# A change to a kernel

A Trainium2 kernel in Tile for eight cores. Each change is traced through the code before it is run; then its result is given, and at the end why.

## The inputs

From the reference program:

~~~python
D_MODEL = 2048
BATCH = 1
SEQ = 256
DEPTH = 1
HEAD_DIM = 128
N_HEADS_DIL = 8
N_HEADS_FOX = 8
D_DIL = N_HEADS_DIL * HEAD_DIM
D_FOX = N_HEADS_FOX * HEAD_DIM
DIL_PATTERNS = ((128, 1), (512, 4), (2048, 16))
MAX_WINDOW = 2048
Q_BLOCK = 128
ROPE_THETA = 500000.0
ROPE_DIM = HEAD_DIM // 4
D_FF = 5632
NORM_EPS = 1e-6
IN_SPLITS = (D_DIL, D_DIL, D_DIL, D_FOX, D_FOX, D_FOX, N_HEADS_FOX, D_MODEL, D_MODEL)
IN_COLS = sum(IN_SPLITS)
kernel_name = "hybrid_dilated_fox_gated_macaron"
_drawn_inputs = setup_float32
def setup_float32(seed: int = 0) -> dict:
    key = jax.random.key(0)
    ks = jax.random.split(key, 20)
    f32 = jnp.float32
    def w(k, shape, fan_in):
        return jax.random.normal(k, shape, f32) * fan_in ** -0.5
    def gain(k):
        return 1.0 + 0.02 * jax.random.normal(k, (DEPTH, D_MODEL), f32)
    return {
        "x": jax.random.normal(ks[0], (BATCH, SEQ, D_MODEL), f32),
        "ffn1_norm": gain(ks[1]),
        "ffn1_w_gate": w(ks[2], (DEPTH, D_MODEL, D_FF), D_MODEL),
        "ffn1_w_up": w(ks[3], (DEPTH, D_MODEL, D_FF), D_MODEL),
        "ffn1_w_down": w(ks[4], (DEPTH, D_FF, D_MODEL), D_FF),
        "mix_norm": gain(ks[5]),
        "w_in": w(ks[6], (DEPTH, D_MODEL, IN_COLS), D_MODEL),
        "b_forget": 4.0 + jax.random.normal(ks[7], (DEPTH, N_HEADS_FOX), f32),
        "b_gate_dil": 0.02 * jax.random.normal(ks[8], (DEPTH, D_MODEL), f32),
        "b_gate_fox": 0.02 * jax.random.normal(ks[9], (DEPTH, D_MODEL), f32),
        "w_proj_dil": w(ks[10], (DEPTH, D_DIL, D_MODEL), D_DIL),
        "w_proj_fox": w(ks[11], (DEPTH, D_FOX, D_MODEL), D_FOX),
        "w_out": w(ks[12], (DEPTH, D_MODEL, D_MODEL), D_MODEL),
        "ffn2_norm": gain(ks[13]),
        "ffn2_w_gate": w(ks[14], (DEPTH, D_MODEL, D_FF), D_MODEL),
        "ffn2_w_up": w(ks[15], (DEPTH, D_MODEL, D_FF), D_MODEL),
        "ffn2_w_down": w(ks[16], (DEPTH, D_FF, D_MODEL), D_FF),
        "final_norm": 1.0 + 0.02 * jax.random.normal(ks[17], (D_MODEL,), f32),
    }
def setup_float32(seed=0):
    import zlib
    import numpy as np
    out = dict(_drawn_inputs(seed))
    spreads = {}
    factors = {'ffn1_norm': 6.193,
     'mix_norm': 8.0,
     'b_gate_dil': 49.476,
     'b_gate_fox': 47.422,
     'ffn2_norm': 7.144,
     'final_norm': 7.996}
    for name, (base, spread) in spreads.items():
        noise = np.random.default_rng([zlib.crc32(name.encode()), seed]).standard_normal(out[name].shape)
        drawn = base * np.exp(spread * noise) if base else spread * noise
        out[name] = __import__('jax').numpy.asarray(drawn.astype(out[name].dtype))
    for name, factor in factors.items():
        out[name] = (out[name] * factor).astype(out[name].dtype)
    return out
def setup_inputs():
    return {k: jnp.asarray(v).astype(jnp.bfloat16) for k, v in setup_float32(0).items()}
~~~

## The kernel

This version passes the check below. Parts that the changes do not touch are left out, as marked.

~~~python
import contextlib
import numpy as np
import ml_dtypes
from concourse import mybir
import concourse.bass as bass
AX = ("core_a", "core_b", "hbm")
ACTF = mybir.ActivationFunctionType
ALU = mybir.AluOpType
ENG = mybir.EngineType
D = 2048
EPS = 1e-6
def input_shard_spec():
    col3 = (None, None, AX)
    return {
        "ffn1_w_gate": col3, "ffn1_w_up": col3, "ffn1_w_down": (None, AX, None),
        "ffn2_w_gate": col3, "ffn2_w_up": col3, "ffn2_w_down": (None, AX, None),
        "w_proj_dil": col3, "w_proj_fox": col3, "w_out": col3,
        "mix_norm": (None, AX), "ffn2_norm": (None, AX),
        "b_gate_dil": (None, AX), "b_gate_fox": (None, AX),
    }
def _tables():
    pos = np.arange(256, dtype=np.float32)
# ... lines 23 to 25 left out
    rope = np.zeros((2, 2, 32, 256), np.float32)
# ... lines 27 to 30 left out
    rope[1, 0] = 1.0
# ... lines 32 to 45 left out
    for ty in range(2):
# ... lines 47 to 49 left out
    ident = np.eye(128, dtype=np.float32)
    u = np.triu(np.ones((128, 128), np.float32))
    u0 = np.concatenate([u, np.ones((128, 128), np.float32)], axis=1)
    shift = np.zeros((128, 240), np.float32)
    same = np.zeros((128, 128), np.float32)
    for i in range(128):
        shift[i, 112 + i % 16] = 1.0
        same[i, i % 16::16] = 1.0
    cb = np.concatenate([rot, u0, shift, same], axis=1)
    sel = np.zeros((8, 128, 4), np.float32)
    for c in range(8):
        sel[c, 0::16, 0] = 1.0
        sel[c, 1 + 2 * (c % 4)::16, 1] = 1.0
        sel[c, 2 + 2 * (c % 4)::16, 2] = 1.0
    return rope, tab, cb.astype(ml_dtypes.bfloat16), ident.astype(ml_dtypes.bfloat16), sel
def kernel(tc, ins, outs):
    nc = tc.nc
    bf, f16, f32 = mybir.dt.bfloat16, mybir.dt.float16, mybir.dt.float32
    rope_n, tab_n, cb_n, id_n, sel_n = _tables()
    rope_d = nc.inline_tensor(rope_n)
# ... lines 70 to 73 left out
    BC = [(b, c) for b in range(2) for c in range(2)]
    SH = 1.0 / 64.0
    with contextlib.ExitStack() as st:
# ... lines 77 to 79 left out
        def psum(dt=f32):
            return pp.tile([128, 512 if dt == f32 else 1024], dt, name="b", tag="b")
        def T(shape, dt, name, **k):
            return pool.tile(shape, dt, name=name, **k)
        def W(shape, dt, name, **k):
            return work.tile(shape, dt, name=name, **{"tag": name, **k})
        ra = {bc: T([128, 8, 128], bf, "ra%d%d" % bc) for bc in BC}
        rx_t = T([128, 4, 8, 128], bf, "rx_t")
        rx = {(b, c): rx_t[:, 2 * b + c] for b, c in BC}
        fin = [rx_t[:, 2 * b:2 * b + 2].rearrange("p a r f -> p (a r f)") for b in range(2)]
        xr = [T([128, 256], f32, f"xr{b}") for b in range(2)]
        ry = {bc: T([128, 8, 128], bf, "ry%d%d" % bc) for bc in BC}
# ... lines 92 to 94 left out
        free_sems = list(cc.sems)
        def exchange(dst, src, **pat):
            sem = free_sems.pop()
            inc = cc.remote_dma_broadcast_einops(dst, src, remote_sem=sem, **pat)
            cc.wait_inc(sem, inc, acquire=[dst])
        def a2a(dst, src):
            exchange(dst, src, rearrange="R p S f -> S p R f")
        def ag(dst, src):
            exchange(dst, src, repeat="R p f -> S p R f")
        st.enter_context(tc.manual_schedule())
        mm = nc.tensor.matmul
        act = nc.scalar.activation
        stt = nc.vector.scalar_tensor_tensor
# ... lines 108 to 110 left out
        mhalf = T([128, 2], f32, "mhalf")
# ... lines 112 to 123 left out
        hT = {"ffn1": h_t[:].bitcast(f16), "ffn2": h_t[:]}
        queue = []
        sync_dep = mybir.DependencyInfo(mybir.DependencyClass.Sync, mybir.DependencyReason.DATA)
        def wdma(out, in_, limit=1 << 20):
            d = nc.sync.dma_start(out=out, in_=in_)
            n = 2
            for e in out.shape:
                n *= e
            if limit:
                tot = n
                for p, pn_ in reversed(queue):
                    tot += pn_
                    if tot > limit:
                        tc.add_manual_dep(d.ins, p.ins.name, sync_dep, reason="bounded queue")
                        break
            queue.append((d, n))
        x_t = T([128, 2, D], bf, "x_t", tag="wg0")
        xsrc = ins["x"][0].rearrange("(b p) d -> p b d", p=128)
        def load_x(q):
            wdma(x_t[:, :, q * 512:(q + 1) * 512], xsrc[:, :, q * 512:(q + 1) * 512], limit=0)
        def gu_tile(pfx):
            return T([128, 16, 1408], bf, pfx + "gu", tag="gu")
        def load_gu(t, pfx, lo, hi):
            for nm, a, b, at in (("gate", 0, 448, 0), ("up", 0, 384, 1024), ("up", 384, 704, 448), ("gate", 448, 704, 768)):
                wdma(t[:, lo:hi, at:at + b - a], ins[f"{pfx}_w_{nm}"][0].rearrange("(k p) f -> p k f", p=128)[:, lo:hi, a:b], limit=(5 << 18) if pfx == "ffn2" else (3 << 20) if lo else 0)
        def gcol(i):
            return i * 128 if i < 3 else 768 + (i - 3) * 128
        def ucol(i):
            return 1024 + i * 128 if i < 3 else 512 + (i - 3) * 128
        def wd_tile(pfx):
            t = T([128, 5, D], bf, pfx + "wd", tag="wd")
            return t, [t[:, k, :] for k in range(5)] + [wdt[:]]
        def load_wd(t, pfx, lo, hi, limit=5 << 18):
            src = ins[pfx + "_w_down"][0]
            wdma(t[:, 0:3, lo:hi], src[0:384, lo:hi].rearrange("(k p) f -> p k f", p=128), limit)
            wdma(t[:, 3:5, lo:hi], src[448:704, lo:hi].rearrange("(k p) f -> p k f", p=128), limit)
            wdma(wdt[0:64, lo:hi], src[384:448, lo:hi], limit)
        load_x(0)
        ident = T([128, 128], bf, "ident")
        nc.scalar.dma_start(out=ident[:], in_=id_d[:])
        ga1 = T([16, 128], bf, "ga1")
        nc.scalar.dma_start(out=ga1[:], in_=ins["ffn1_norm"][0].rearrange("(a b) -> a b", b=128))
        gu1 = gu_tile("ffn1")
        for q in range(8):
            load_gu(gu1, "ffn1", 2 * q, 2 * q + 2)
            if q < 3:
                load_x(q + 1)
        wd1, wd1k = wd_tile("ffn1")
        load_wd(wd1, "ffn1", 0, 1024, 3 << 20)
        load_wd(wd1, "ffn1", 1024, 2048, 3 << 20)
        cbt = T([128, 752], bf, "cbt")
        nc.sync.dma_start(out=cbt[:], in_=cb_d[:])
        rotm, u0, shift, same = cbt[:, 0:128], cbt[:, 128:384], cbt[:, 384:624], cbt[:, 624:752]
        pid = nc.sync.partition_id()
        ty = pid // 4
        hp = pid % 4
        xo_t = T([128, 2, 256], bf, "xo_t")
        nc.sync.dma_start(out=xo_t[:], in_=ins["x"][0, :, bass.ds(pid * 256, 256)].rearrange("(b p) d -> p b d", p=128))
        w_in = ins["w_in"][0]
        nc.sync.dma_start(out=l_wf[:, :, 1:9], in_=w_in[bass.ds(pid * 256, 256), 6144:6152].rearrange("(c p) f -> p c f", p=128))
        wqkv = []
        for j in range(3):
            t = T([128, 16, 256], bf, f"wqkv{j}", tag=f"wqkv{j}")
            for hf in range(4):
                wdma(t[:, hf * 4:(hf + 1) * 4, :],
                     w_in[hf * 512:(hf + 1) * 512, bass.ds(ty * 3072 + hp * 256 + j * 1024, 256)].rearrange("(k p) f -> p k f", p=128), 3 << 18)
            wqkv.append(t)
            if j == 0:
                sel_t = T([128, 4], f32, "sel_t")
                nc.sync.dma_start(out=sel_t[:], in_=sel_d[bass.ds(pid, 1), :, :].rearrange("o p t -> p (o t)"))
            if j == 1:
                rope_t = T([32, 2, 256], f32, "rope_t")
                nc.sync.dma_start(out=rope_t[:], in_=rope_d[bass.ds(ty, 1), :, :, :].rearrange("o c p t -> p (o c) t"))
                tab_t = T([128, 385], f32, "tab_t")
                nc.sync.dma_start(out=tab_t[:], in_=tab_d[bass.ds(ty, 1), :, :].rearrange("o p t -> p (o t)"))
                bfb = T([128, 2], bf, "bfb")
                nc.sync.dma_start(out=bfb[:], in_=ins["b_forget"][:, bass.ds(hp * 2, 2)].to_broadcast([128, 2]))
        def bc(ap, n):
            return ap.rearrange("p (o t) -> p o t", o=1).to_broadcast([ap.shape[0], n, ap.shape[1]])
        xT = T([128, 16, 256], f16, "xT", tag="wg1")
        junk = T([128, D], bf, "junk", tag="snd0")
        ssq = T([128, 2, 4], f32, "ssq")
        dg = T([128, 2, 128], f16, "dg")
        g1c = T([128, 16], f32, "g1c")
        gt = T([128, 8], f32, "gt")
        hb = T([128, 4], f32, "hb")
        est = T([128, 2], f32, "est")
        rt = T([128, 2], f32, "rt")
        identf = T([128, 128], f32, "identf")
        def x_sq(q):
            v = [x_t[:, b, q * 512:(q + 1) * 512] for b in range(2)]
            act(junk[:, 0:512], v[1], ACTF.Square, accum_out=ssq[:, 1, q:q + 1])
            nc.vector.tensor_tensor_reduce(junk[:, 512:1024], v[0], v[0], 1.0, 0.0, ALU.mult, ALU.add, ssq[:, 0, q:q + 1])
        def x_trans(q):
            for half in range(2):
                tp = psum()
                k0 = 4 * q + 2 * half
                for kk in range(2):
                    for b in range(2):
                        mm(tp[:, (kk * 2 + b) * 128:(kk * 2 + b + 1) * 128], x_t[:, b, (k0 + kk) * 128:(k0 + kk + 1) * 128], dg[:, b, :], start=True, stop=True)
                if half:
                    for kk in range(2):
                        act(xT[:, k0 + kk, :], tp[:, kk * 256:(kk + 1) * 256], ACTF.Copy, scale=g1c[:, k0 + kk:k0 + kk + 1])
                else:
                    nc.vector.tensor_tensor(xT[:, k0:k0 + 2, :], tp[:].rearrange("p (k t) -> p k t", k=2),
                                            g1c[:, k0:k0 + 2].rearrange("p (k o) -> p k o", o=1).to_broadcast([128, 2, 256]), ALU.mult)
        gps = psum(bf)
        nc.tensor.transpose(gps[:, 0:16], ga1[:], ident[0:16, 0:16])
        x_sq(0)
        nc.vector.tensor_scalar(est[:], ssq[:, :, 0], 1.0 / 512, EPS, ALU.mult, ALU.add)
        nc.gpsimd.tensor_tensor(est[:], est[:], mhalf[:], ALU.pow)
        nc.vector.tensor_copy(g1c[:], gps[:, 0:16])
        for b in range(2):
            nc.vector.tensor_scalar(dg[:, b, :], ident[:], est[:, b:b + 1], None, ALU.mult)
        x_trans(0)
        ga2 = T([8, 128], bf, "ga2")
        for i, nm in enumerate(("mix_norm", "ffn2_norm", "b_gate_dil", "b_gate_fox")):
            nc.gpsimd.dma_start(out=ga2[2 * i:2 * i + 2, :], in_=ins[nm][0].rearrange("(a b) -> a b", b=128))
        def rstat_full():
            nc.vector.tensor_reduce(rt[:], ssq[:], mybir.AxisListType.X, ALU.add)
            nc.vector.tensor_scalar(rt[:], rt[:], 1.0 / D, EPS, ALU.mult, ALU.add)
            nc.gpsimd.tensor_tensor(rt[:], rt[:], mhalf[:], ALU.pow)
            nc.gpsimd.tensor_copy(identf[:], ident[:])
            e16 = T([128, 2], f16, "e16")
            nc.vector.tensor_copy(e16[:], est[:])
            rr = T([128, 2, 2], f32, "rr")
            nc.vector.tensor_copy(rr[:, 0, :], e16[:])
            nc.vector.reciprocal(rr[:, 0, :], rr[:, 0, :])
            nc.vector.tensor_tensor(rr[:, 0, :], rr[:, 0, :], rt[:], ALU.mult)
            nc.vector.tensor_scalar(rr[:, 1, :], rt[:], 1.0, SH, ALU.min, ALU.mult)
            imt = T([128, 2], f32, "imt")
            nc.vector.reciprocal(imt[:], rr[:, 1, :])
            dgf = W([128, 4, 128], f32, "dgf", tag="big", bufs=3)
            for i in range(4):
                nc.vector.tensor_scalar(dgf[:, i, :], identf[:], rr[:, i // 2, i % 2:i % 2 + 1], None, ALU.mult)
            return dgf, imt
        def rstat_bc(dgf):
            rp = psum()
            mm(rp[:], one_f[:], dgf[:].rearrange("p b t -> p (b t)"), start=True, stop=True)
            rb_ = T([128, 512], f32, "rrb_rmb")
            nc.vector.tensor_copy(rb_[:], rp[:])
            return rb_[:, 0:256], rb_[:, 256:512]
# ... lines 266 to 272 left out
        def glu1_out(h, zu, s):
            stt(h, zu[:, 1, :], SH, s[:], ALU.mult, ALU.mult)
        def glu1_mixed(bank):
            zu = W([64, 2, 256], f32, "zu1", tag="big", bufs=3)
            nc.vector.tensor_tensor(zu[:, 0, :], bank[0:64, 0:256], rrb[0:64, :], ALU.mult)
            nc.vector.tensor_tensor(zu[:, 1, :], bank[64:128, 0:256], rrb[64:128, :], ALU.mult)
            s = W([64, 256], f32, "sl")
            act(s[:], zu[:, 0, :], ACTF.Silu)
            return hT["ffn1"][0:64, 5, :], zu, s
        def view(ap, dt):
            return ap if dt == bf else ap.bitcast(dt)
        KD = (0, 1, 2, 5, 3, 4)
        snds = {}
        def down1(b, c, g):
            if g == 0 and c == 0:
                snds[b] = T([128, 2, 8, 128], f16, f"snd{b}", tag=f"snd{b}")
            ps = psum()
            for ri in range(4):
                m = (g * 4 + ri) * 2 + c
                for k in KD:
                    mm(ps[:, ri * 128:(ri + 1) * 128], wd1k[k][:, m * 128:(m + 1) * 128], hT["ffn1"][:, k, b * 128:(b + 1) * 128], start=(k == 0), stop=(k == 4))
            o = snds[b][:, c, g * 4:g * 4 + 4, :].rearrange("p a f -> p (a f)")
            if g:
                nc.vector.tensor_copy(o, ps[:])
                a2a(view(ra[b, c][:], f16), snds[b][:, c])
            else:
                act(o, ps[:], ACTF.Copy)
        def reduce_x(src, mul, xin, xout):
            rs = W([128, 128], f32, "rs")
            nc.vector.tensor_reduce(rs[:], src.rearrange("p s f -> p f s"), mybir.AxisListType.X, ALU.add)
            stt(xout, rs[:], mul, xin, ALU.mult, ALU.add)
        sqs = {}
        def square(xs, b, c):
            if c == 0:
                sqs[b] = W([128, 2, 128], bf, "sq")
            act(sqs[b][:, c, :], xs, ACTF.Square)
        def stats(b, stage, xg=None):
            ps = psum()
            for c in range(2):
                mm(ps[:, 0:128], l_one[:], sqs[b][:, c, :], start=(c == 0), stop=(c == 1 and xg is None))
            if xg is not None:
                for c in range(2):
                    mm(ps[:, 0:128], l_wf[:, c, :], xg[b, c][:], start=False, stop=(c == 1))
            ss = W([16, 128], f32, "ss")
            nc.vector.tensor_copy(ss[:], ps[0:16, 0:128])
            exchange(st_r[stage][b][:], ss[:], repeat="R p f -> S (R p) f")
        def rtok(stage, b, name, inv=None):
            ps = psum()
            mm(ps[:, 0:4], st_r[stage][b][:], sel_t[:], start=True, stop=True)
            t = W([128, 1], f32, "rtv")
            nc.vector.tensor_scalar(t[:], ps[:, 0:1], 1.0 / D, EPS, ALU.mult, ALU.add)
            r = T([128, 1], f32, name)
            nc.gpsimd.tensor_tensor(r[:], t[:], mhalf[:, 0:1], ALU.pow)
            if inv is not None:
                nc.vector.tensor_tensor(r[:], r[:], inv, ALU.mult)
            return r, ps
        def rdiag(rt_):
            dgr = W([128, 128], f32, "dgr")
            nc.vector.tensor_scalar(dgr[:], identf[:], rt_[:], None, ALU.mult)
            return dgr
        def rbc(dgr, name):
            ps = psum()
            mm(ps[:, 0:128], one_f[:], dgr[:], start=True, stop=True)
            r = T([128, 128], f32, name)
            nc.vector.tensor_copy(r[:], ps[:, 0:128])
            return r
        banks = [psum() for _ in range(5)]
        mb = psum()
        def gu1_mixed(ks):
            for k in ks:
                mm(mb[:, 0:256], gu1[:, k, 384:512], xT[:, k, :], start=(k == 0), stop=(k == 15))
        def gu1_pair(i, ks):
            for j, col in enumerate((gcol(i), ucol(i))):
                for k in ks:
                    mm(banks[i][:, j * 256:(j + 1) * 256], gu1[:, k, col:col + 128], xT[:, k, :],
                       start=(k == 0 and j == 0), stop=(k == 15), skip_group_check=True)
        def gu1_all(ks):
            gu1_mixed(ks)
            for i in range(5):
                gu1_pair(i, ks)
# ... lines 353 to 372 left out
        act(warm[:], warm[:], ACTF.Exp)
        xres = T([128, 2, 2, 128], f32, "xres", tag="xres_x2")
        tp = psum(bf)
        for b in range(2):
            for c in range(2):
                nc.tensor.transpose(tp[:, (b * 2 + c) * 128:(b * 2 + c + 1) * 128], xo_t[:, b, c * 128:(c + 1) * 128], ident[:])
        nc.vector.tensor_copy(xres[:].rearrange("p b c t -> p (b c t)"), tp[:, 0:512])
        x1 = T([128, 2, 2, 128], f32, "x1")
        xg = {}
        def x1_piece(b, c):
            reduce_x(view(ra[b, c][:], f16), 0.5 / SH, xres[:, b, c, :], x1[:, b, c, :])
            xg[b, c] = T([128, 128], f16, "xg%d%d" % (b, c), tag="xg%d%d" % (b, c))
            stt(xg[b, c][:], x1[:, b, c, :], gt[:, c:c + 1], rmb[:, b * 128:(b + 1) * 128], ALU.mult, ALU.mult)
            ag(view(rx[b, c], f16), xg[b, c][:])
            square(x1[:, b, c, :], b, c)
        down1(0, 0, 0)
        down1(0, 1, 0)
        down1(0, 0, 1)
        down1(0, 1, 1)
        down1(1, 0, 0)
        x1_piece(0, 0)
        down1(1, 0, 1)
        x1_piece(0, 1)
        down1(1, 1, 0)
        down1(1, 1, 1)
        stats(0, 0, xg)
        x1_piece(1, 0)
        wg = []
        for j in range(2):
            t = T([128, 16, 256], bf, f"wg{j}", tag=f"wg{j}")
            for hf in range(4):
                wdma(t[:, hf * 4:(hf + 1) * 4, :],
                     w_in[hf * 512:(hf + 1) * 512, bass.ds(pid * 256 + 6152 + j * 2048, 256)].rearrange("(k p) f -> p k f", p=128), 3 << 18)
            wg.append(t)
        wp = []
        for j, nm in enumerate(("w_proj_dil", "w_proj_fox")):
            t = T([128, 8, 256], bf, f"wp{j}", tag=f"snd{j}")
            wdma(t[:], ins[nm][0].rearrange("(k p) f -> p k f", p=128))
            wp.append(t)
        gu2 = gu_tile("ffn2")
        for q in range(4):
            load_gu(gu2, "ffn2", 4 * q, 4 * q + 4)
        x1_piece(1, 1)
        def chunks(t, b, dt=bf):
            return [view(t[b, c][:], dt)[:, R, :] for c in range(2) for R in range(8)]
        KO = [2 * R + c for c in range(2) for R in range(8)]
        qk = T([128, 4, 256], f16, "qk")
        v = T([128, 2, 256], bf, "v")
        scale = 128 ** -0.5
        lu = [T([128, 2, 128 * (2 - b)], f32, f"lu{b}") for b in range(2)]
        mc = [T([128, 2, 128 * (b + 1)], f32, f"mc{b}") for b in range(2)]
        rb, rtk, fl, psq = {}, {}, {}, {}
        def qk_mm(b, js):
            xc = chunks(rx, b, f16)
            if b not in psq:
                psq[b] = psum()
            for j in js:
                for k in range(16):
                    mm(psq[b][:, j * 128:(j + 1) * 128], wqkv[j // 2][:, KO[k], (j % 2) * 128:(j % 2 + 1) * 128], xc[k], start=(k == 0), stop=(k == 15))
        def r_mm(b):
            rtk[b], fl[b] = rtok(0, b, f"rmk{b}", imt[:, b:b + 1])
        def r_bc(b):
            rb[b] = rbc(rdiag(rtk[b]), f"rm{b}")
        z = T([128, 2, 2], f32, "fz")
        az = T([128, 2, 2], f32, "faz")
        def forget_a():
            for b in range(2):
                stt(z[:, b, :], fl[b][:, 1:3], rtk[b][:], bfb[:], ALU.mult, ALU.add)
            stt(az[:], z[:], -1.0, z[:], ALU.mult, ALU.max)
            act(az[:], az[:], ACTF.Exp, scale=-1.0)
            act(az[:], az[:], ACTF.Ln, bias=1.0)
        def forget_b():
            nc.vector.tensor_scalar(z[:], z[:], 0.0, None, ALU.min)
            nc.vector.tensor_tensor(z[:], az[:], z[:], ALU.subtract)
            nc.vector.tensor_scalar(z[:], z[:], tab_t[:, 0:1], None, ALU.mult)
            for b in range(2):
                for h in range(2):
                    nc.vector.tensor_scalar(lu[b][:, h, :], u0[:, 0:128 * (2 - b)], z[:, b, h:h + 1], None, ALU.mult)
        def qk_evac(b):
            tok = slice(b * 128, (b + 1) * 128)
            stt(qk[:, 0:2, tok], psq[b][:, 0:256].rearrange("p (a t) -> p a t", t=128), scale, bc(rb[b][:], 2), ALU.mult, ALU.mult)
            nc.vector.tensor_tensor(qk[:, 2:4, tok], psq[b][:, 256:512].rearrange("p (a t) -> p a t", t=128), bc(rb[b][:], 2), ALU.mult)
        def v_mm(b):
            xc = chunks(rx, b, f16)
            psv = psum()
            for k in range(16):
                mm(psv[:, 0:256], xc[k], wqkv[2][:, KO[k], :], start=(k == 0), stop=(k == 15))
            act(v[:, b, :], psv[:, 0:256], ACTF.Copy, scale=rtk[b][:])
        def rope(b):
            tok = slice(b * 128, (b + 1) * 128)
            psr = psum()
            mm(psr[:], rotm, qk[:, :, tok], start=True, stop=True)
            tq = W([32, 4, 128], f32, "tq", tag="big", bufs=3)
            nc.gpsimd.tensor_tensor(tq[:], qk[0:32, :, tok], bc(rope_t[:, 0, tok], 4), ALU.mult)
            tr = W([32, 4, 128], f32, "tr", tag="big", bufs=3)
            nc.vector.tensor_tensor(tr[:], psr[0:32, :].rearrange("p (a t) -> p a t", t=128), bc(rope_t[:, 1, tok], 4), ALU.mult)
            nc.vector.tensor_tensor(qk[0:32, :, tok], tq[:], tr[:], ALU.add)
        def bias():
            psc = psum()
            for h in range(2):
                mm(psc[:, h * 256 + 128:(h + 1) * 256], one_f[:], lu[0][:, h, 128:256], start=True, stop=False)
                mm(psc[:, h * 256 + 128:(h + 1) * 256], one_f[:], lu[1][:, h, :], start=False, stop=True)
                mm(psc[:, h * 256:h * 256 + 128], one_f[:], lu[0][:, h, 0:128], start=True, stop=True)
            pv = psc[:].rearrange("p (h t) -> p h t", h=2)
            for b in range(2):
                w = 128 * (b + 1)
                nc.vector.tensor_tensor(mc[b][:], pv[:, :, 0:w], bc(tab_t[:, 1 + 128 * b:1 + 128 * b + w], 2), ALU.add)
        pn = {}
        smx = {}
        def scores(b):
            w = 128 * (b + 1)
            ps = psum()
            for h in range(2):
                mm(ps[:, h * w:(h + 1) * w], qk[:, h, b * 128:(b + 1) * 128], qk[:, 2 + h, 0:w], start=True, stop=True)
            smx[b] = []
            for h in range(2):
                sc = W([128, w], f32, "sc%d" % b)
                nm = W([128, 1], f32, "nm")
                nc.vector.tensor_tensor_reduce(sc[:], ps[:, h * w:(h + 1) * w], mc[b][:, h, :], -1.0, 3.0e38, ALU.add, ALU.min, nm[:])
                den = W([128, 1], f32, "den%d" % b)
                act(sc[:], sc[:], ACTF.Exp, bias=nm[:], scale=-1.0, accum_out=den[:])
                smx[b].append((sc, den))
        def softmax(b):
            for h in range(2):
                sc, den = smx[b][h]
                rd = W([128, 1], f32, "rd")
                nc.vector.reciprocal(rd[:], den[:])
                pb = W([128, 128 * (b + 1)], bf, f"pb{b}")
                nc.vector.tensor_scalar(pb[:], sc[:], rd[:], None, ALU.mult)
                pn[b, h] = pb
        pts = {}
        def att_t(b):
            w = 128 * (b + 1)
            pst = psum(bf)
            for h in range(2):
                for kb in range(b + 1):
                    nc.tensor.transpose(pst[:, h * w + kb * 128:h * w + (kb + 1) * 128], pn[b, h][:, kb * 128:(kb + 1) * 128], ident[:])
            pts[b] = W([128, 512], bf, "pt")
            nc.vector.tensor_copy(pts[b][:, 0:w], pst[:, 0:w])
            act(pts[b][:, w:2 * w], pst[:, w:2 * w], ACTF.Copy)
        def att_v(b):
            w = 128 * (b + 1)
            psy = psum()
            for h in range(2):
                for kb in range(b + 1):
                    mm(psy[:, h * 128:(h + 1) * 128], v[:, kb, h * 128:(h + 1) * 128], pts[b][:, h * w + kb * 128:h * w + (kb + 1) * 128], start=(kb == 0), stop=(kb == b))
            for h in range(2):
                ys = T([128, 128], bf, "ys%d%d" % (b, h))
                if h:
                    act(ys[:], psy[:, 128:256], ACTF.Copy)
                else:
                    nc.vector.tensor_copy(ys[:], psy[:, 0:128])
                ag(ry[b, h][:], ys[:])
        th = [T([128, 4, 128], f16, f"th{b}") for b in range(2)]
        psg = {}
        def gates(b, j):
            if j == 0:
                psg[b] = psum()
            xc = chunks(rx, b, f16)
            for k in range(16):
                mm(psg[b][:, j * 128:(j + 1) * 128], wg[j // 2][:, KO[k], (j % 2) * 128:(j % 2 + 1) * 128], xc[k], start=(k == 0), stop=(k == 15))
        def gates_fin(b):
            gz = W([128, 4, 128], f32, "gz", tag="big", bufs=3)
            nc.vector.tensor_tensor(gz[:], psg[b][:].rearrange("p (a t) -> p a t", t=128), bc(rb[b][:], 4), ALU.mult)
            for j in range(4):
                act(th[b][:, j, :], gz[:, j, :], ACTF.Tanh, bias=hb[:, j:j + 1], scale=0.5)
        def proj(b):
            ps = psum()
            t = W([128, 4, 128], f32, "mt", tag="big", bufs=3)
            for c in range(2):
                for br in range(2):
                    o = (c * 2 + br) * 128
                    for h in range(2):
                        for R in range(4):
                            mm(ps[:, o:o + 128], wp[br][:, 2 * R + h, c * 128:(c + 1) * 128], ry[b, h][:, 4 * br + R, :], start=(h == 0 and R == 0), stop=(h == 1 and R == 3))
                stt(t[:, 2 * c:2 * c + 2, :], th[b][:].rearrange("p (r c) t -> p c r t", c=2)[:, c], 1.0,
                    ps[:, c * 256:(c + 1) * 256].rearrange("p (r t) -> p r t", r=2), ALU.add, ALU.mult)
                ms = T([128, 128], bf, "ms%d%d" % (b, c))
                nc.vector.tensor_tensor(ms[:], t[:, 2 * c, :], t[:, 2 * c + 1, :], ALU.add)
                ag(ra[b, c][:], ms[:])
        def wout(b):
            mcx = chunks(ra, b)
            for c in range(2):
                ps = psum()
                for k in range(16):
                    mm(ps[:, 0:128], wo[:, KO[k], c * 128:(c + 1) * 128], mcx[k], start=(k == 0), stop=(k == 15))
                stt(x2[:, b, c, :], ps[:, 0:128], 0.5, x1[:, b, c, :], ALU.mult, ALU.add)
                t = T([128, 128], bf, "xh%d%d" % (b, c), tag="xg%d%d" % (b, c))
                act(t[:], x2[:, b, c, :], ACTF.Copy, scale=gt[:, 2 + c:3 + c])
                ag(rx[b, c], t[:])
                square(x2[:, b, c, :], b, c)
        def x2_tokens(b):
            ps = psum()
            for c in range(2):
                mm(ps[:, c * 128:(c + 1) * 128], x2[:, b, c, :], identf[:], start=True, stop=True)
            t = W([128, 256], f32, "x2s", tag="sl")
            nc.vector.tensor_copy(t[:], ps[:, 0:256])
            exchange(xr[b][:], t[:], rearrange="R (S p) f -> S (R p) f")
        qk_mm(0, range(2))
        r_mm(0)
        qk_mm(0, range(2, 4))
        r_bc(0)
        qk_evac(0)
        v_mm(0)
        stats(1, 0, xg)
        rope(0)
        qk_mm(1, range(2))
        r_mm(1)
        r_bc(1)
        forget_a()
        qk_mm(1, range(2, 4))
        qk_evac(1)
        v_mm(1)
        wo = T([128, 16, 256], bf, "wo", tag="wqkv2")
        for hf in range(2):
            wdma(wo[:, hf * 8:(hf + 1) * 8, :], ins["w_out"][0, hf * 1024:(hf + 1) * 1024, :].rearrange("(k p) f -> p k f", p=128))
        rope(1)
        forget_b()
        gates(0, 0)
        bias()
        scores(0)
        scores(1)
        softmax(0)
        gates(0, 1)
        gates(0, 2)
        softmax(1)
        att_t(0)
        gates(0, 3)
        att_v(0)
        gates_fin(0)
        gates(1, 0)
        att_t(1)
        gates(1, 1)
        att_v(1)
        gates(1, 2)
        proj(0)
        gates(1, 3)
        gates_fin(1)
        proj(1)
        x2 = T([128, 2, 2, 128], f32, "x2", tag="xres_x2")
        wd2, wd2k = wd_tile("ffn2")
        load_wd(wd2, "ffn2", 0, 1024)
        load_wd(wd2, "ffn2", 1024, 2048)
        act(warm[:], warm[:], ACTF.Silu)
        wout(0)
        wout(1)
        r2 = {}
        def glu2(bank, i, r, b, pairs):
            zu = W([128, 2 * pairs, 128], bf, "zu")
            nc.vector.tensor_tensor(zu[:], bank[:, 0:256 * pairs].rearrange("p (a t) -> p a t", t=128), bc(r, 2 * pairs), ALU.mult)
            zv = zu[:].rearrange("p (a g) t -> p a g t", g=2)
            s = W([128, pairs, 128], bf, "s2")
            act(s[:], zv[:, :, 0, :], ACTF.Silu)
            nc.vector.tensor_tensor(hT["ffn2"][:, i:i + pairs, b * 128:(b + 1) * 128], zv[:, :, 1, :], s[:], ALU.mult)
        def glu2_mixed(bank, r, b):
# ... lines 628 to 632 left out
            nc.vector.tensor_tensor(hT["ffn2"][0:64, 5, b * 128:(b + 1) * 128], z[:, 1, :], s[:], ALU.mult)
        def gu2_pair(ps, i, a, b, cs=(0, 1)):
            xc = chunks(rx, b)
            for j, col in enumerate((gcol(i), ucol(i))):
                o = (a * 2 + j) * 128
                for k in range(16):
                    mm(ps[:, o:o + 128], gu2[:, KO[k], col:col + 128], xc[k], start=(k == 0), stop=(k == 15))
        def gu2_mixed(b):
            xc = chunks(rx, b)
            ps = psum()
            for k in range(16):
                mm(ps[:, 0:128], gu2[:, KO[k], 384:512], xc[k], start=(k == 0), stop=(k == 15))
            return ps
        gfin = T([128, 256], bf, "gfin")
        for j in range(8):
            nc.sync.dma_start(out=gfin[16 * j:16 * j + 16, :], in_=ins["final_norm"][j * 256:(j + 1) * 256].rearrange("(o f) -> o f", o=1).to_broadcast([16, 256]))
        p0 = psum()
        gu2_pair(p0, 0, 0, 0)
        stats(0, 1)
        gu2_pair(p0, 1, 1, 0)
        pm = gu2_mixed(0)
        r2k0, _ = rtok(1, 0, "r2k0")
        d0 = rdiag(r2k0)
        stats(1, 1)
        p1 = psum()
        gu2_pair(p1, 2, 0, 0)
        r2[0] = rbc(d0, "r20")
        glu2(p0, 0, r2[0][:], 0, 2)
        gu2_pair(p1, 3, 1, 0)
        r2k1, _ = rtok(1, 1, "r2k1")
        d1 = rdiag(r2k1)
# ... lines 664 to 671 left out
        pm = gu2_mixed(1)
        glu2_mixed(pm, r2[1][:], 1)
        for i in (0, 2):
            ps = psum()
            gu2_pair(ps, i, 0, 1)
            gu2_pair(ps, i + 1, 1, 1)
            glu2(ps, i, r2[1][:], 1, 2)
        ps = psum()
        gu2_pair(ps, 4, 0, 1)
        glu2(ps, 4, r2[1][:], 1, 1)
        samef = T([128, 128], f32, "samef")
        nc.gpsimd.tensor_copy(samef[:], same)
        def down2(b, half):
            if half == 0:
                snds[b] = T([128, D], bf, f"sndb{b}", tag=f"snd{b}")
            for dq in (2 * half, 2 * half + 1):
                ps = psum()
                for k in KD:
                    mm(ps[:], hT["ffn2"][:, k, b * 128:(b + 1) * 128], wd2k[k][:, dq * 512:(dq + 1) * 512], start=(k == 0), stop=(k == 4))
                o = snds[b][:, dq * 512:(dq + 1) * 512]
                if dq % 2:
                    nc.vector.tensor_copy(o, ps[:])
                else:
                    act(o, ps[:], ACTF.Copy)
            exchange(ry[b, half][:].rearrange("p a f -> p (a f)"), snds[b][:, half * 1024:(half + 1) * 1024], rearrange="R (S p) f -> S (R p) f")
        red = {}
        def reduce_tok(b, half):
            if half == 0:
                red[b] = psum()
            src = ry[b, half][:].rearrange("p a f -> p (a f)")
            for j in range(4 * half, 4 * half + 4):
                mm(red[b][:, 0:256], shift[:, 112 - 16 * j:240 - 16 * j], src[:, (j % 4) * 256:(j % 4 + 1) * 256], start=(j == 0), stop=(j == 7))
        def finish(b):
            x3 = W([128, 256], f32, "x3", tag="sc")
            stt(x3[:], red[b][:, 0:256], 0.5, xr[b][:], ALU.mult, ALU.add)
            jk = W([128, 256], f32, "x3sq", tag="sl")
            sq = T([128, 1], f32, f"sq3{b}")
            act(jk[:], x3[:], ACTF.Square, accum_out=sq[:])
            ps = psum()
            mm(ps[:, 0:1], samef[:], sq[:], start=True, stop=True)
            r = T([128, 1], f32, f"r3{b}")
            nc.vector.tensor_tensor(x3[:], x3[:], gfin[:], ALU.mult)
            nc.vector.tensor_scalar(r[:], ps[:, 0:1], 1.0 / D, EPS, ALU.mult, ALU.add)
            nc.gpsimd.tensor_tensor(r[:], r[:], mhalf[:, 0:1], ALU.pow)
            o = T([128, 256], bf, f"o{b}")
            nc.vector.tensor_scalar(o[:], x3[:], r[:], None, ALU.mult)
            exchange(fin[b].rearrange("p (j f) -> p j f", j=8), o[:], repeat="R (j p) f -> S (R p) j f", sizes={"j": 8})
            nc.sync.dma_start(out=outs[0][0, b * 128:(b + 1) * 128, :], in_=fin[b])
        down2(0, 0)
        down2(0, 1)
        down2(1, 0)
        reduce_tok(0, 0)
        reduce_tok(0, 1)
        down2(1, 1)
        finish(0)
        reduce_tok(1, 0)
        reduce_tok(1, 1)
        finish(1)
~~~

## The check

Each version is built for the chip and then run in the instruction-level simulator with its race detector on. The run must end, and the outputs must be finite and agree with the reference within bounds. A version can fail by a data race, a semaphore race, a deadlock, NaN or inf, wrong values, a read of memory that it has not written, or a refusal by the build. The simulator fills memory that was never written with NaN and refuses most reads of bytes that still belong to an earlier tile. Tile gives a tile its slot at its first write; tiles of one tag take their slots in the order in which the code first writes them, while other ready work may be reordered; a deadlock over slots is found when the kernel is built.

## Change 1, to the kernel above

~~~diff
--- before.py
+++ after.py
@@ -58,7 +58,7 @@
     cb = np.concatenate([rot, u0, shift, same], axis=1)
     sel = np.zeros((8, 128, 4), np.float32)
     for c in range(8):
-        sel[c, 0::16, 0] = 1.0
+        sel[c, 0::16, 0] = 1.0 / D
         sel[c, 1 + 2 * (c % 4)::16, 1] = 1.0
         sel[c, 2 + 2 * (c % 4)::16, 2] = 1.0
     return rope, tab, cb.astype(ml_dtypes.bfloat16), ident.astype(ml_dtypes.bfloat16), sel
@@ -143,9 +143,11 @@
             wdma(x_t[:, :, q * 512:(q + 1) * 512], xsrc[:, :, q * 512:(q + 1) * 512], limit=0)
         def gu_tile(pfx):
             return T([128, 16, 1408], bf, pfx + "gu", tag="gu")
-        def load_gu(t, pfx, lo, hi):
-            for nm, a, b, at in (("gate", 0, 448, 0), ("up", 0, 384, 1024), ("up", 384, 704, 448), ("gate", 448, 704, 768)):
-                wdma(t[:, lo:hi, at:at + b - a], ins[f"{pfx}_w_{nm}"][0].rearrange("(k p) f -> p k f", p=128)[:, lo:hi, a:b], limit=(5 << 18) if pfx == "ffn2" else (3 << 20) if lo else 0)
+        def load_gu(t, pfx, lo, hi, parts=range(4), limit=3 << 20):
+            cols = (("gate", 0, 448, 0), ("up", 0, 384, 1024), ("up", 384, 704, 448), ("gate", 448, 704, 768))
+            for i in parts:
+                nm, a, b, at = cols[i]
+                wdma(t[:, lo:hi, at:at + b - a], ins[f"{pfx}_w_{nm}"][0].rearrange("(k p) f -> p k f", p=128)[:, lo:hi, a:b], limit)
         def gcol(i):
             return i * 128 if i < 3 else 768 + (i - 3) * 128
         def ucol(i):
@@ -165,7 +167,7 @@
         nc.scalar.dma_start(out=ga1[:], in_=ins["ffn1_norm"][0].rearrange("(a b) -> a b", b=128))
         gu1 = gu_tile("ffn1")
         for q in range(8):
-            load_gu(gu1, "ffn1", 2 * q, 2 * q + 2)
+            load_gu(gu1, "ffn1", 2 * q, 2 * q + 2, limit=(3 << 20) if q else 0)
             if q < 3:
                 load_x(q + 1)
         wd1, wd1k = wd_tile("ffn1")
@@ -186,7 +188,7 @@
             t = T([128, 16, 256], bf, f"wqkv{j}", tag=f"wqkv{j}")
             for hf in range(4):
                 wdma(t[:, hf * 4:(hf + 1) * 4, :],
-                     w_in[hf * 512:(hf + 1) * 512, bass.ds(ty * 3072 + hp * 256 + j * 1024, 256)].rearrange("(k p) f -> p k f", p=128), 3 << 18)
+                     w_in[hf * 512:(hf + 1) * 512, bass.ds(ty * 3072 + hp * 256 + j * 1024, 256)].rearrange("(k p) f -> p k f", p=128), 1 << 19)
             wqkv.append(t)
             if j == 0:
                 sel_t = T([128, 4], f32, "sel_t")
@@ -210,10 +212,14 @@
         est = T([128, 2], f32, "est")
         rt = T([128, 2], f32, "rt")
         identf = T([128, 128], f32, "identf")
+        samef = T([128, 128], f32, "samef")
+        def rsqrt(out, mean):
+            nc.vector.tensor_scalar(out, mean, EPS, None, ALU.add)
+            nc.gpsimd.tensor_tensor(out, out, mhalf[:, 0:out.shape[1]], ALU.pow)
         def x_sq(q):
             v = [x_t[:, b, q * 512:(q + 1) * 512] for b in range(2)]
-            act(junk[:, 0:512], v[1], ACTF.Square, accum_out=ssq[:, 1, q:q + 1])
-            nc.vector.tensor_tensor_reduce(junk[:, 512:1024], v[0], v[0], 1.0, 0.0, ALU.mult, ALU.add, ssq[:, 0, q:q + 1])
+            act(junk[:, 0:512], v[1], ACTF.Square, scale=512 ** -0.5, accum_out=ssq[:, 1, q:q + 1])
+            nc.vector.tensor_tensor_reduce(junk[:, 512:1024], v[0], v[0], 1.0 / 512, 0.0, ALU.mult, ALU.add, ssq[:, 0, q:q + 1])
         def x_trans(q):
             for half in range(2):
                 tp = psum()
@@ -230,8 +236,7 @@
         gps = psum(bf)
         nc.tensor.transpose(gps[:, 0:16], ga1[:], ident[0:16, 0:16])
         x_sq(0)
-        nc.vector.tensor_scalar(est[:], ssq[:, :, 0], 1.0 / 512, EPS, ALU.mult, ALU.add)
-        nc.gpsimd.tensor_tensor(est[:], est[:], mhalf[:], ALU.pow)
+        rsqrt(est[:], ssq[:, :, 0])
         nc.vector.tensor_copy(g1c[:], gps[:, 0:16])
         for b in range(2):
             nc.vector.tensor_scalar(dg[:, b, :], ident[:], est[:, b:b + 1], None, ALU.mult)
@@ -241,9 +246,10 @@
             nc.gpsimd.dma_start(out=ga2[2 * i:2 * i + 2, :], in_=ins[nm][0].rearrange("(a b) -> a b", b=128))
         def rstat_full():
             nc.vector.tensor_reduce(rt[:], ssq[:], mybir.AxisListType.X, ALU.add)
-            nc.vector.tensor_scalar(rt[:], rt[:], 1.0 / D, EPS, ALU.mult, ALU.add)
-            nc.gpsimd.tensor_tensor(rt[:], rt[:], mhalf[:], ALU.pow)
+            nc.vector.tensor_scalar(rt[:], rt[:], 0.25, None, ALU.mult)
+            rsqrt(rt[:], rt[:])
             nc.gpsimd.tensor_copy(identf[:], ident[:])
+            nc.gpsimd.tensor_copy(samef[:], same)
             e16 = T([128, 2], f16, "e16")
             nc.vector.tensor_copy(e16[:], est[:])
             rr = T([128, 2, 2], f32, "rr")
@@ -297,10 +303,16 @@
                 a2a(view(ra[b, c][:], f16), snds[b][:, c])
             else:
                 act(o, ps[:], ACTF.Copy)
-        def reduce_x(src, mul, xin, xout):
-            rs = W([128, 128], f32, "rs")
-            nc.vector.tensor_reduce(rs[:], src.rearrange("p s f -> p f s"), mybir.AxisListType.X, ALU.add)
-            stt(xout, rs[:], mul, xin, ALU.mult, ALU.add)
+        def reduce_x(src, mul, xin, xout, pe):
+            if pe:
+                ps = psum()
+                for R in range(8):
+                    mm(ps[:, 0:128], ident[:], src[:, R, :], start=(R == 0), stop=(R == 7))
+                stt(xout, ps[:, 0:128], mul, xin, ALU.mult, ALU.add)
+            else:
+                rs = W([128, 128], f32, "rs")
+                nc.vector.tensor_reduce(rs[:], src.rearrange("p s f -> p f s"), mybir.AxisListType.X, ALU.add)
+                stt(xout, rs[:], mul, xin, ALU.mult, ALU.add)
         sqs = {}
         def square(xs, b, c):
             if c == 0:
@@ -319,10 +331,8 @@
         def rtok(stage, b, name, inv=None):
             ps = psum()
             mm(ps[:, 0:4], st_r[stage][b][:], sel_t[:], start=True, stop=True)
-            t = W([128, 1], f32, "rtv")
-            nc.vector.tensor_scalar(t[:], ps[:, 0:1], 1.0 / D, EPS, ALU.mult, ALU.add)
             r = T([128, 1], f32, name)
-            nc.gpsimd.tensor_tensor(r[:], t[:], mhalf[:, 0:1], ALU.pow)
+            rsqrt(r[:], ps[:, 0:1])
             if inv is not None:
                 nc.vector.tensor_tensor(r[:], r[:], inv, ALU.mult)
             return r, ps
@@ -380,20 +390,20 @@
         x1 = T([128, 2, 2, 128], f32, "x1")
         xg = {}
         def x1_piece(b, c):
-            reduce_x(view(ra[b, c][:], f16), 0.5 / SH, xres[:, b, c, :], x1[:, b, c, :])
+            reduce_x(view(ra[b, c][:], f16), 0.5 / SH, xres[:, b, c, :], x1[:, b, c, :], (b, c) != (0, 0))
             xg[b, c] = T([128, 128], f16, "xg%d%d" % (b, c), tag="xg%d%d" % (b, c))
             stt(xg[b, c][:], x1[:, b, c, :], gt[:, c:c + 1], rmb[:, b * 128:(b + 1) * 128], ALU.mult, ALU.mult)
             ag(view(rx[b, c], f16), xg[b, c][:])
             square(x1[:, b, c, :], b, c)
         down1(0, 0, 0)
+        down1(0, 0, 1)
         down1(0, 1, 0)
-        down1(0, 0, 1)
         down1(0, 1, 1)
         down1(1, 0, 0)
         x1_piece(0, 0)
         down1(1, 0, 1)
+        down1(1, 1, 0)
         x1_piece(0, 1)
-        down1(1, 1, 0)
         down1(1, 1, 1)
         stats(0, 0, xg)
         x1_piece(1, 0)
@@ -402,7 +412,7 @@
             t = T([128, 16, 256], bf, f"wg{j}", tag=f"wg{j}")
             for hf in range(4):
                 wdma(t[:, hf * 4:(hf + 1) * 4, :],
-                     w_in[hf * 512:(hf + 1) * 512, bass.ds(pid * 256 + 6152 + j * 2048, 256)].rearrange("(k p) f -> p k f", p=128), 3 << 18)
+                     w_in[hf * 512:(hf + 1) * 512, bass.ds(pid * 256 + 6152 + j * 2048, 256)].rearrange("(k p) f -> p k f", p=128), 1 << 19)
             wg.append(t)
         wp = []
         for j, nm in enumerate(("w_proj_dil", "w_proj_fox")):
@@ -411,8 +421,7 @@
             wp.append(t)
         gu2 = gu_tile("ffn2")
         for q in range(4):
-            load_gu(gu2, "ffn2", 4 * q, 4 * q + 4)
-        x1_piece(1, 1)
+            load_gu(gu2, "ffn2", 4 * q, 4 * q + 4, (0, 1), 5 << 18)
         def chunks(t, b, dt=bf):
             return [view(t[b, c][:], dt)[:, R, :] for c in range(2) for R in range(8)]
         KO = [2 * R + c for c in range(2) for R in range(8)]
@@ -537,16 +546,16 @@
             for j in range(4):
                 act(th[b][:, j, :], gz[:, j, :], ACTF.Tanh, bias=hb[:, j:j + 1], scale=0.5)
         def proj(b):
-            ps = psum()
             t = W([128, 4, 128], f32, "mt", tag="big", bufs=3)
             for c in range(2):
+                ps = psum()
                 for br in range(2):
-                    o = (c * 2 + br) * 128
+                    o = br * 128
                     for h in range(2):
                         for R in range(4):
                             mm(ps[:, o:o + 128], wp[br][:, 2 * R + h, c * 128:(c + 1) * 128], ry[b, h][:, 4 * br + R, :], start=(h == 0 and R == 0), stop=(h == 1 and R == 3))
                 stt(t[:, 2 * c:2 * c + 2, :], th[b][:].rearrange("p (r c) t -> p c r t", c=2)[:, c], 1.0,
-                    ps[:, c * 256:(c + 1) * 256].rearrange("p (r t) -> p r t", r=2), ALU.add, ALU.mult)
+                    ps[:, 0:256].rearrange("p (r t) -> p r t", r=2), ALU.add, ALU.mult)
                 ms = T([128, 128], bf, "ms%d%d" % (b, c))
                 nc.vector.tensor_tensor(ms[:], t[:, 2 * c, :], t[:, 2 * c + 1, :], ALU.add)
                 ag(ra[b, c][:], ms[:])
@@ -566,53 +575,54 @@
             for c in range(2):
                 mm(ps[:, c * 128:(c + 1) * 128], x2[:, b, c, :], identf[:], start=True, stop=True)
             t = W([128, 256], f32, "x2s", tag="sl")
-            nc.vector.tensor_copy(t[:], ps[:, 0:256])
+            nc.vector.tensor_scalar(t[:], ps[:, 0:256], 2.0, None, ALU.mult)
             exchange(xr[b][:], t[:], rearrange="R (S p) f -> S (R p) f")
-        qk_mm(0, range(2))
+        qk_mm(0, (0,))
+        x1_piece(1, 1)
+        qk_mm(0, (1, 2))
         r_mm(0)
-        qk_mm(0, range(2, 4))
+        qk_mm(0, (3,))
+        stats(1, 0, xg)
+        v_mm(0)
         r_bc(0)
         qk_evac(0)
-        v_mm(0)
-        stats(1, 0, xg)
+        qk_mm(1, (0, 1))
+        r_mm(1)
         rope(0)
-        qk_mm(1, range(2))
-        r_mm(1)
+        qk_mm(1, (2, 3))
         r_bc(1)
         forget_a()
-        qk_mm(1, range(2, 4))
         qk_evac(1)
+        gates(0, 0)
+        rope(1)
+        forget_b()
         v_mm(1)
         wo = T([128, 16, 256], bf, "wo", tag="wqkv2")
         for hf in range(2):
             wdma(wo[:, hf * 8:(hf + 1) * 8, :], ins["w_out"][0, hf * 1024:(hf + 1) * 1024, :].rearrange("(k p) f -> p k f", p=128))
-        rope(1)
-        forget_b()
-        gates(0, 0)
+        for q in range(4):
+            load_gu(gu2, "ffn2", 4 * q, 4 * q + 4, (2, 3), 3 << 18)
         bias()
         scores(0)
+        gates(0, 1)
         scores(1)
         softmax(0)
-        gates(0, 1)
         gates(0, 2)
         softmax(1)
         att_t(0)
         gates(0, 3)
         att_v(0)
-        gates_fin(0)
         gates(1, 0)
         att_t(1)
         gates(1, 1)
         att_v(1)
+        gates_fin(0)
         gates(1, 2)
-        proj(0)
         gates(1, 3)
         gates_fin(1)
+        proj(0)
         proj(1)
         x2 = T([128, 2, 2, 128], f32, "x2", tag="xres_x2")
-        wd2, wd2k = wd_tile("ffn2")
-        load_wd(wd2, "ffn2", 0, 1024)
-        load_wd(wd2, "ffn2", 1024, 2048)
         act(warm[:], warm[:], ACTF.Silu)
         wout(0)
         wout(1)
@@ -643,14 +653,23 @@
             for k in range(16):
                 mm(ps[:, 0:128], gu2[:, KO[k], 384:512], xc[k], start=(k == 0), stop=(k == 15))
             return ps
+        p0, pm = psum(), psum()
+        xc = chunks(rx, 0)
+        for h in range(2):
+            for o, col in enumerate((gcol(0), ucol(0), gcol(1), ucol(1))):
+                for k in range(8 * h, 8 * h + 8):
+                    first = mm(p0[:, o * 128:(o + 1) * 128], gu2[:, KO[k], col:col + 128], xc[k], start=(k == 0 and o == 0), stop=(k == 15), skip_group_check=True)
+            for k in range(8 * h, 8 * h + 8):
+                mm(pm[:, 0:128], gu2[:, KO[k], 384:512], xc[k], start=(k == 0), stop=(k == 15))
+            if h == 0:
+                stats(0, 1)
+        wd2, wd2k = wd_tile("ffn2")
+        load_wd(wd2, "ffn2", 0, 1024)
+        load_wd(wd2, "ffn2", 1024, 2048)
+        tc.add_manual_dep(queue[-6][0].ins, first.ins.name, sync_dep, reason="after the exchange")
         gfin = T([128, 256], bf, "gfin")
         for j in range(8):
             nc.sync.dma_start(out=gfin[16 * j:16 * j + 16, :], in_=ins["final_norm"][j * 256:(j + 1) * 256].rearrange("(o f) -> o f", o=1).to_broadcast([16, 256]))
-        p0 = psum()
-        gu2_pair(p0, 0, 0, 0)
-        stats(0, 1)
-        gu2_pair(p0, 1, 1, 0)
-        pm = gu2_mixed(0)
         r2k0, _ = rtok(1, 0, "r2k0")
         d0 = rdiag(r2k0)
         stats(1, 1)
@@ -679,51 +698,45 @@
         ps = psum()
         gu2_pair(ps, 4, 0, 1)
         glu2(ps, 4, r2[1][:], 1, 1)
-        samef = T([128, 128], f32, "samef")
-        nc.gpsimd.tensor_copy(samef[:], same)
-        def down2(b, half):
-            if half == 0:
+        def down2(b, dq):
+            if dq == 0:
                 snds[b] = T([128, D], bf, f"sndb{b}", tag=f"snd{b}")
-            for dq in (2 * half, 2 * half + 1):
-                ps = psum()
-                for k in KD:
-                    mm(ps[:], hT["ffn2"][:, k, b * 128:(b + 1) * 128], wd2k[k][:, dq * 512:(dq + 1) * 512], start=(k == 0), stop=(k == 4))
-                o = snds[b][:, dq * 512:(dq + 1) * 512]
-                if dq % 2:
-                    nc.vector.tensor_copy(o, ps[:])
-                else:
-                    act(o, ps[:], ACTF.Copy)
-            exchange(ry[b, half][:].rearrange("p a f -> p (a f)"), snds[b][:, half * 1024:(half + 1) * 1024], rearrange="R (S p) f -> S (R p) f")
+            ps = psum()
+            for k in KD:
+                mm(ps[:], hT["ffn2"][:, k, b * 128:(b + 1) * 128], wd2k[k][:, dq * 512:(dq + 1) * 512], start=(k == 0), stop=(k == 4))
+            o = snds[b][:, dq * 512:(dq + 1) * 512]
+            nc.vector.tensor_copy(o[:, 0:256], ps[:, 0:256])
+            act(o[:, 256:512], ps[:, 256:512], ACTF.Copy)
+            dst = ry[b, dq // 2][:].rearrange("p a f -> p (a f)")[:, dq % 2 * 512:dq % 2 * 512 + 512]
+            exchange(dst, o, rearrange="R (S p) f -> S (R p) f")
         red = {}
-        def reduce_tok(b, half):
-            if half == 0:
+        def reduce_tok(b, dq):
+            if dq == 0:
                 red[b] = psum()
-            src = ry[b, half][:].rearrange("p a f -> p (a f)")
-            for j in range(4 * half, 4 * half + 4):
-                mm(red[b][:, 0:256], shift[:, 112 - 16 * j:240 - 16 * j], src[:, (j % 4) * 256:(j % 4 + 1) * 256], start=(j == 0), stop=(j == 7))
+                mm(red[b][:, 0:256], identf[:], xr[b][:], start=True, stop=False)
+            src = ry[b, dq // 2][:].rearrange("p a f -> p (a f)")
+            for j in (2 * dq, 2 * dq + 1):
+                mm(red[b][:, 0:256], shift[:, 112 - 16 * j:240 - 16 * j], src[:, (j % 4) * 256:(j % 4 + 1) * 256], start=False, stop=(j == 7))
         def finish(b):
-            x3 = W([128, 256], f32, "x3", tag="sc")
-            stt(x3[:], red[b][:, 0:256], 0.5, xr[b][:], ALU.mult, ALU.add)
             jk = W([128, 256], f32, "x3sq", tag="sl")
             sq = T([128, 1], f32, f"sq3{b}")
-            act(jk[:], x3[:], ACTF.Square, accum_out=sq[:])
+            act(jk[:], red[b][:, 0:256], ACTF.Square, scale=0.5 * D ** -0.5, accum_out=sq[:])
+            x3 = W([128, 256], f32, "x3", tag="sc1")
+            stt(x3[:], red[b][:, 0:256], 0.5, gfin[:], ALU.mult, ALU.mult)
             ps = psum()
             mm(ps[:, 0:1], samef[:], sq[:], start=True, stop=True)
             r = T([128, 1], f32, f"r3{b}")
-            nc.vector.tensor_tensor(x3[:], x3[:], gfin[:], ALU.mult)
-            nc.vector.tensor_scalar(r[:], ps[:, 0:1], 1.0 / D, EPS, ALU.mult, ALU.add)
-            nc.gpsimd.tensor_tensor(r[:], r[:], mhalf[:, 0:1], ALU.pow)
+            rsqrt(r[:], ps[:, 0:1])
             o = T([128, 256], bf, f"o{b}")
             nc.vector.tensor_scalar(o[:], x3[:], r[:], None, ALU.mult)
             exchange(fin[b].rearrange("p (j f) -> p j f", j=8), o[:], repeat="R (j p) f -> S (R p) j f", sizes={"j": 8})
             nc.sync.dma_start(out=outs[0][0, b * 128:(b + 1) * 128, :], in_=fin[b])
-        down2(0, 0)
-        down2(0, 1)
-        down2(1, 0)
-        reduce_tok(0, 0)
-        reduce_tok(0, 1)
-        down2(1, 1)
+        for dq in range(4):
+            down2(0, dq)
+        for dq in range(4):
+            down2(1, dq)
+            reduce_tok(0, dq)
         finish(0)
-        reduce_tok(1, 0)
-        reduce_tok(1, 1)
+        for dq in range(4):
+            reduce_tok(1, dq)
         finish(1)
~~~

### Trace

1. Inventory, in diff order.
 - `sel[c, 0::16, 0] = 1.0 / D`: column 0 of `sel_t`.
 - `load_gu`: gains `parts` and `limit`; ffn1's q=0 keeps limit 0.
 - `wqkv` and `wg` limits: 3<<18 to 1<<19.
 - `samef` moves early; its copy runs in `rstat_full`. New helper `rsqrt`.
 - `x_sq`, `est`, `rt`, `rtok`: means are scaled at the source; tag `rtv` goes.
 - `reduce_x`: PE path through `ident` and a new PSUM tile.
 - `down1` and `x1_piece` reordered; `x1_piece(1, 1)` moves between `qk_mm` parts.
 - gu2 loads split: parts (0,1) early, (2,3) after `wo`.
 - `proj`: one bank per c.
 - `x2_tokens`: factor 2. Attention and gates reordered.
 - `p0`/`pm` built in two K halves with `stats(0, 1)` between; wd2 loads moved behind a manual dependency.
 - `down2`/`reduce_tok` by quarters; `finish` reads `red` directly, with `x3` in tag `sc1`.

2. Is every mean still divided exactly once? `x_sq` on ACT gives (x·512^-0.5)², summed: the mean over 512. On DVE, `tensor_tensor_reduce(..., 1.0 / 512, 0.0, mult, add, ...)` scales before reducing, as its use in `scores` with -1.0 requires. `rt` sums four means and multiplies by 0.25: the mean over 2048. In `rtok`, `ps[:, 0:1]` is already divided through `sel`; columns 1 and 2, used by `forget_a`, stay at 1.0. 1/2048 is exact in f32.

3. Are `rsqrt`'s operands legal? `nc.vector.tensor_scalar(out, mean, EPS, None, ALU.add)` reads PSUM on DVE and writes SBUF; the pow then runs on GpSimd over SBUF only, with `mhalf[:, 0:out.shape[1]]` two wide for `est` and `rt`, one wide for `r`. The Trainium skill's PSUM page bars GpSimd from PSUM, and no PSUM operand reaches it.

4. `nc.gpsimd.tensor_copy(samef[:], same)` now runs in `rstat_full`. `same` is a slice of `cbt`, loaded by `nc.sync.dma_start(out=cbt[:], ...)` before the function's definition. GpSimd stalls until that DMA lands. Could that close a cycle? The sync queue ahead of it holds x, gu1 and wd1 loads, first tenants of their slots, bounded only by earlier DMAs. No cycle; `samef` is written long before `finish`.

5. PE reduction: `mm(ps[:, 0:128], ident[:], src[:, R, :], start=(R == 0), stop=(R == 7))`, with R=0 clearing and 1..7 adding. bf16 against f16 already occurs in `down1`. `stt` takes one PSUM tensor and SBUF `xin`. `(0,0)` keeps the DVE path.

6. Reordered `down1`: `snds[0]` is created at (0,0,0); (0,0,1) completes c=0 and sends; (0,1,0) and (0,1,1) complete c=1. Each send sees both its g halves. `x1_piece(0, 1)` makes PE wait on remote data, but every core has issued (0,1,1) earlier, so no mutual wait arises. `stats(0, 0, xg)` still follows both xg tiles of b=0.

7. `x1_piece(1, 1)` after `qk_mm(0, (0,))`: `psq[0]` holds a closed j=0 group. Later j groups start in the same bank; clearing bits leaves completed data intact. `stats(1, 0, xg)` follows `x1_piece(1, 1)`, and `r_mm(1)` follows that.

8. PSUM life: from `psq[0]`, held tiles before `forget_a` are at most fl0, fl1, `psq[1]` and short ones. `psg[0]` now lives from before `rope(1)` until `gates_fin(0)`, past `psg[1]`'s first write. With a fixed rotation of eight, `psg[1]` would be the eighth tile after it (rope, v, bias, two scores, att_t, att_v, then psg[1]) and would need its slot. Tile allocates from a pool of free slots, however, and the intervening tiles are released by readers already in program order. The bank count itself is in unprinted lines.

9. `gates_fin(0)`, `gates_fin(1)`, then both `proj`: tag `big` is written tq, tr, tq, tr, gz, gz, mt, mt with three slots. Each reader precedes the write that reuses its slot. `proj` writes columns 0:256 of its bank and reads 0:256.

10. Cross-core reuse. `wout(0)` overwrites peers' `rx[0,*]`, but needs `ms` from every peer, which needs that peer's `th[0]`, thus its `gates(0,*)`. For b=1 the same chain runs through `th[1]`. `proj`'s writes to `ra[1,1]` need `ry[1]` from all peers, hence data computed after their PE read `ra[1,1]`.

11. gu2 columns: parts (0,1) fill 0:448 and 1024:1408; (2,3) fill 448:768 and 768:1024. The first gu2 matmul comes later in program than both loads, including mixed columns 384:512. (2,3) queues behind `wo`, which waits for `v_mm(1)`; nothing before `v_mm(1)` needs either.

12. `p0`: only o=0, k=0 has start. By the skill's PSUM page that clears the whole bank's bits; o=1,2,3 at k=0 overwrite, k=1..15 add, the second half included. `pm` and `stats` use other banks. Offsets 0, 128, 256, 384 match the old `(a * 2 + j) * 128`.

13. `queue[-6]`: two `load_wd` calls append six DMAs, so this is the first wd2 DMA. It waits for `first`, the last p0 matmul (o=3, k=15). That matmul needs rx and gu2, both issued earlier. No cycle, and wd2 is read only in `down2`.

14. `down2`: DVE and ACT read halves of one bank; Tile orders same-bank pairs. For dq=0 dst is ry[b,0] columns 0:512; dq=1, 512:1024; dq=3, ry[b,1] 512:1024. `reduce_tok` with j=2dq, 2dq+1 reads (j%4)*256: 0, 256; 512, 768; for dq=3, 512, 768. These match. `stop` falls at j=7.

15. `red` starts with `identf`·`xr`, and `xr` now carries 2·x2; 0.5·red equals x2 + 0.5·ffn. Square with scale 0.5·D^-0.5 gives (0.5·red)²/D, and `samef` sums over chunks. `x3` is 0.5·red·gfin. The calls to `x2_tokens` are in unprinted lines, but it defines the same exchange into `xr` as before. ACT and DVE both read `red[b]`; Tile serializes the bank. `sc1` has the same [128,256] f32 shape.

16. Semaphores: `exchange` pops one each. Printed calls formerly total 4+4+4+4+4+4+2+4+2 = 32; `down2` now makes 8, so 36. Does `cc.sems` hold 36? Its construction is left out and cannot be settled here; no increment is shared in any case, as each pop is unique.

17. `fin[0]` lies over `rx[0,*]`. `finish(0)` requires every peer's `down2(0, 3)`, which follows that peer's gu2 reads of rx on PE. For b=1 likewise.

18. Weighing: no printed line yields a fault. The open item is the semaphore list's length, which would be a build refusal if short. The riskiest new access is the quartered write into `ry`, closed by `cc.wait_inc(sem, inc, acquire=[dst])` on exactly the slice that `reduce_tok` reads. A pass is the forecast.

Verdict before the run: it passes the check (chance of passing: 80 in 100).

### Result

The version passed the check.

## Why change 1 passed

A near version was refused by the build:

~~~text
ValueError: I-238: Engine Pool is invalid for TensorScalarPtr instruction. Must be DVE. A scalar_tensor_tensor runs only on the Vector engine (DVE), and the compiler refuses the program. Use nc.vector.scalar_tensor_tensor
~~~

From that version to this one:

~~~diff
--- before.py
+++ after.py
@@ -215,5 +215,6 @@
         samef = T([128, 128], f32, "samef")
         def rsqrt(out, mean):
-            nc.gpsimd.scalar_tensor_tensor(out, mean, EPS, mhalf[:, 0:out.shape[1]], ALU.add, ALU.pow)
+            nc.vector.tensor_scalar(out, mean, EPS, None, ALU.add)
+            nc.gpsimd.tensor_tensor(out, out, mhalf[:, 0:out.shape[1]], ALU.pow)
         def x_sq(q):
             v = [x_t[:, b, q * 512:(q + 1) * 512] for b in range(2)]
~~~

The new helper `rsqrt` is the easiest place to break, because it serves four call sites: `est`, `rt`, `rtok`'s `r`, reached by four calls of `rtok`, and `finish`'s `r`, reached by two calls of `finish`. Two of the sources, `ps[:, 0:1]` in `rtok` and in `finish`, lie in PSUM.

The near version did everything in one Pool instruction: `nc.gpsimd.scalar_tensor_tensor(out, mean, EPS, mhalf[:, 0:out.shape[1]], ALU.add, ALU.pow)`. The build refused it with "Engine Pool is invalid for TensorScalarPtr instruction. Must be DVE". The message supplies that rule: a scalar_tensor_tensor runs only on DVE.

The passing version splits it. `nc.vector.tensor_scalar(out, mean, EPS, None, ALU.add)` runs on DVE, which may read PSUM, and writes SBUF. `nc.gpsimd.tensor_tensor(out, out, mhalf[:, 0:out.shape[1]], ALU.pow)` is an ordinary two-tensor Pool instruction whose operands are all in SBUF.

The Trainium skill's page on PSUM adds a second rule: GpSimd cannot access PSUM. The near version also handed Pool a PSUM `mean` in `rtok` and `finish`. The message does not name that, and a refusal for it alone was not run.

The kernel before the change had the same split: `tensor_scalar` on DVE, then the Pool `pow` on SBUF tiles.

On a chip. No chip run of this version is shown, and a pass in the simulator leaves that open.

The trace in hindsight. The forecast was right. Step 3 decided it: it set the add on DVE, where PSUM may be read, and the `pow` on GpSimd over SBUF only, with `mhalf` two wide for `est` and `rt` and one wide for `r`. It did not consider a fused Pool instruction.

On recount, one word of step 16 is wrong: not all of its 32 exchanges are printed calls, since two of them come from the `x2_tokens` calls, which step 15 itself places in left-out lines. With those two counted, the 32 exchanges become 36, the wd2 loads are six, and `psg[1]` is the eighth PSUM tile after `psg[0]`.

Step 8 rested on an unprinted bank count, step 15 on unprinted `x2_tokens` calls, and step 16 on the unprinted length of `cc.sems`. Step 4 took the call of `rstat_full` from left-out lines. The pass settles that the semaphores, the PSUM slots and the new order suffice in the build and simulator.

To carry over. When arithmetic is gathered into a shared helper, check for every call that the chosen instruction exists on the named engine and that the engine may access the memory of each operand; here the DVE-only scalar_tensor_tensor and the PSUM sources decide it.
